# A change to a kernel

A Trainium2 kernel in Tile for eight cores. Each change is traced through the code before it is run; then its result is given, and at the end why.

## The inputs

From the reference program:

~~~python
D_MODEL = 1024
BATCH = 1
SEQ = 512
DEPTH = 2
MEM_LEN = 256
MIX_WIDTH = D_MODEL
A_WIDTH = MIX_WIDTH // 2
HGRN_HEAD_DIM = 128
HGRN_HEADS = A_WIDTH // HGRN_HEAD_DIM
HGRN_CHUNK = 64
B_WIDTH = MIX_WIDTH - A_WIDTH
CONV_WIDTH = 31
C_WIDTH = MIX_WIDTH // 2
MOBA_HEAD_DIM = 64
MOBA_HEADS = C_WIDTH // MOBA_HEAD_DIM
MOBA_BLOCK = 256
MOBA_TOPK = 3
MOBA_QCHUNK = 64
D_WIDTH = MIX_WIDTH - C_WIDTH
SGU_CHUNK = 128
SGU_GROUPS = 4
SGU_GROUP_DIM = D_WIDTH // SGU_GROUPS
XA_HEADS = 4
XA_HEAD_DIM = D_MODEL // XA_HEADS
FFN_HIDDEN = ((-(-8 * D_MODEL // 3) + 255) // 256) * 256
EVEN_IN = 4 * A_WIDTH + 2 * B_WIDTH
ODD_IN = 3 * C_WIDTH + 2 * D_WIDTH
N_EVEN = (DEPTH + 1) // 2
N_ODD = DEPTH // 2
EPS = 1e-6
kernel_name = 'hybrid_hgrn2_conv_moba_sgu_trunk'
_first_inputs = setup_float32
_narrow_inputs = setup_float32
~~~

The reference program's inputs, by name, type and shape, before any split over the cores:

~~~text
x: bfloat16 [1, 512, 1024]
mem: bfloat16 [1, 256, 1024]
norm_mix: bfloat16 [2, 1024]
norm_xattn: bfloat16 [2, 1024]
norm_ffn: bfloat16 [2, 1024]
mem_norm: bfloat16 [1024]
final_norm: bfloat16 [1024]
w_in_ab: bfloat16 [1, 1024, 3072]
w_out_ab: bfloat16 [1, 1024, 1024]
hgrn_lower_bounds: bfloat16 [3, 512]
hgrn_out_norm: bfloat16 [1, 512]
conv_dw_w: bfloat16 [1, 31, 512]
conv_dw_b: bfloat16 [1, 512]
conv_ln_g: bfloat16 [1, 512]
conv_ln_b: bfloat16 [1, 512]
w_in_cd: bfloat16 [1, 1024, 2560]
w_out_cd: bfloat16 [1, 1024, 1024]
sgu_ln_g: bfloat16 [1, 512]
sgu_ln_b: bfloat16 [1, 512]
sgu_w: bfloat16 [1, 4, 128, 128]
sgu_b: bfloat16 [1, 4, 128]
xa_wq: bfloat16 [2, 1024, 1024]
xa_wkv: bfloat16 [2, 1024, 2048]
xa_wo: bfloat16 [2, 1024, 1024]
ffn_w_in: bfloat16 [2, 1024, 5632]
ffn_w_out: bfloat16 [2, 2816, 1024]
~~~

## The kernel

This version passes the check below. Parts that the changes do not touch are left out, as marked.

~~~python
import math
from concourse import mybir
import concourse.bass as bass
F32 = mybir.dt.float32
BF = mybir.dt.bfloat16
AF = mybir.ActivationFunctionType
ALU = mybir.AluOpType
AX = mybir.AxisListType
G8 = [list(range(8))]
# ... lines 10 to 16 stand in the diff
def kernel(tc, ins, outs):
    nc = tc.nc
    out = outs[0]
    pid = nc.sync.partition_id()
    h128 = (pid // 2) * 128
    h256 = (pid // 2) * 256
    p64 = pid * 64
# ... lines 24 to 26 left out
    ld = nc.sync.dma_start
    import contextlib
    with contextlib.ExitStack() as es:
        cp = es.enter_context(tc.sbuf_pool(name="consts", bufs=1))
        wp = es.enter_context(tc.sbuf_pool(name="weights", bufs=1))
        bp = es.enter_context(tc.sbuf_pool(name="big", bufs=1))
        tp = es.enter_context(tc.sbuf_pool(name="tmp", bufs=1))
        pm = es.enter_context(tc.psum_pool(name="pmm", bufs=6))
        pt = es.enter_context(tc.psum_pool(name="ptp", bufs=2))
        ET = mybir.EngineType
        es.enter_context(tc.manual_schedule(engines={ET.PE, ET.DVE, ET.Activation, ET.SP}))
        def T(name, dt=F32, n=512):
            if dt == F32:
                return tp.tile([128, 512], F32, tag="fr", name=name, bufs=8)
            return tp.tile([128, 512], BF, tag="br", name=name, bufs=9)
        def mm_ps():
            return pm.tile([128, 512], F32, tag="mm", name="mm")
        def tp_ps():
            return pt.tile([128, 1024], BF, tag="tp", name="tp")
# ... lines 46 to 50 left out
        def after(a, b):
            tc.add_manual_dep(a.ins, b.ins.name, mybir.DependencyInfo(mybir.DependencyClass.Sync, mybir.DependencyReason.DATA), reason="gate")
        def warm(n, w=512):
            if n > 0:
                ps = mm_ps()
                for _ in range(n):
                    nc.tensor.matmul(ps[:, 0:w], wz[:, 0:128], wz[:, 0:w], start=True, stop=True)
        xt = bp.tile([128, 4, 1024], BF, tag="big1", name="xt")
        x_src = ins["x"][0].rearrange("(t p) d -> p t d", p=128)
# ... lines 60 to 66 left out
        rows1 = cp.tile([32, 128], BF, name="rows1")
        nc.vector.memset(rows1[:], 0.0)
        rows2 = cp.tile([64, 128], BF, name="rows2")
        nc.vector.memset(rows2[:], 0.0)
        ones_b = cp.tile([128, 128], BF, name="ones_b")
        nc.gpsimd.memset(ones_b[:], 1.0)
        ident = cp.tile([128, 128], BF, name="ident")
        nc.gpsimd.affine_select(out=ident[:], in_=ones_b[:], pattern=[[-1, 128]], compare_op=ALU.is_equal, fill=0.0, base=0, channel_multiplier=1)
        ld(out=rows1[0:3, :], in_=ins["hgrn_lower_bounds"][:, bass.ds(h128, 128)])
        ld(out=rows1[3:19, 0:64], in_=ins["conv_dw_w"][0, 0:16, bass.ds(p64, 64)])
        ld(out=rows1[3:18, 64:128], in_=ins["conv_dw_w"][0, 16:31, bass.ds(p64, 64)])
        ld(out=rows1[19:20, 64:128], in_=ins["conv_dw_b"][:, bass.ds(p64, 64)])
        ld(out=rows1[20:28, :], in_=ins["mem_norm"].rearrange("(c p) -> c p", p=128))
        W0 = wp.tile([128, 8, 512], BF, tag="Win", name="W0")
        w0s = ins["w_in_ab"][0].rearrange("(c p) n -> p c n", p=128)
        ld(out=W0[:, :, 0:128], in_=w0s[:, :, bass.ds(h128 + 512, 128)])
        memt = tp.tile([128, 1024], BF, name="memt")
        ld(out=memt[:], in_=ins["mem"][0, bass.ds(mh128, 128), :])
        for k, o in ((0, 1024), (1, 2560), (2, 1536), (3, 2048)):
            ld(out=W0[:, :, 256 + 64 * k:320 + 64 * k], in_=w0s[:, :, bass.ds(p64 + o, 64)])
        ld(out=W0[:, :, 128:256], in_=w0s[:, :, bass.ds(h128, 128)])
        def load_kq(l, gate=None):
            w = {}
            w["k"] = wp.tile([128, 8, 256], BF, tag="xk", name="xk", bufs=2)
            d = ld(out=w["k"][:], in_=ins["xa_wkv"][l].rearrange("(c p) n -> p c n", p=128)[:, :, bass.ds(h256, 256)])
            if gate is not None:
                after(d, gate)
            w["q"] = wp.tile([128, 8, 256], BF, tag="xq", name="xq", bufs=2)
            ld(out=w["q"][:], in_=ins["xa_wq"][l].rearrange("(c p) n -> p c n", p=128)[:, :, bass.ds(h256, 256)])
            return w
        def load_v(l, w):
            w["v"] = wp.tile([128, 8, 256], BF, tag="xv", name="xv")
            ld(out=w["v"][:], in_=ins["xa_wkv"][l].rearrange("(c p) n -> p c n", p=128)[:, :, bass.ds(h256 + 1024, 256)])
        def load_xo(l, w):
            w["o"] = wp.tile([128, 2, 1024], BF, tag="xo", name="xo")
            ld(out=w["o"][:], in_=ins["xa_wo"][l, bass.ds(h256, 256), :].rearrange("(t p) n -> p t n", p=128))
        def load_wout(src, gate=None):
            w = wp.tile([128, 8, 1024], BF, tag="WO", name="WO")
            s = src.rearrange("(w r p) n -> w p r n", w=2, r=8)
            for k in range(2):
                a = ld(out=w[k * 64:k * 64 + 64, :, :], in_=s[k])
# ... lines 108 to 113 stand in the diff
            if gate is not None:
                after(d, gate)
            return t
        def load_ffn_out(l, gate=None):
            f = wp.tile([128, 3, 1024], BF, tag="WF", name="WF")
            d = ld(out=f[:, 0:2, :], in_=ins["ffn_w_out"][l, bass.ds(p352, 256), :].rearrange("(t p) n -> p t n", p=128))
            if gate is not None:
                after(d, gate)
            ld(out=f[0:96, 2, :], in_=ins["ffn_w_out"][l, bass.ds(p352 + 256, 96), :])
            return f
        def mid_loads():
            ld(out=rows2[0:16, :], in_=ins["norm_xattn"].rearrange("l (c p) -> (l c) p", p=128))
            ld(out=rows2[16:32, :], in_=ins["norm_ffn"].rearrange("l (c p) -> (l c) p", p=128))
            ld(out=rows2[32:40, 0:64], in_=ins["hgrn_out_norm"][0].rearrange("(c p) -> c p", p=64))
            ld(out=rows2[32:40, 64:128], in_=ins["conv_ln_g"][0].rearrange("(c p) -> c p", p=64))
            ld(out=rows2[40:48, 64:128], in_=ins["conv_ln_b"][0].rearrange("(c p) -> c p", p=64))
            ld(out=rows2[48:49, 64:128], in_=ins["sgu_ln_g"][:, bass.ds(p64, 64)])
        hold = {}
        mid_loads()
        xw = load_kq(0)
        load_v(0, xw)
        load_xo(0, xw)
        WOl = load_wout(ins["w_out_ab"][0])
        xo = cp.tile([128, 512], BF, name="xo_res")
        for hf in range(2):
            ld(out=xo[hf * 64:hf * 64 + 64, :], in_=ins["x"][0, bass.ds(p64, 64), hf * 512:hf * 512 + 512])
        mhalf = cp.tile([128, 8], F32, name="mhalf")
        nc.gpsimd.memset(mhalf[:], -0.5)
        cmask = cp.tile([128, 128], BF, name="cmask")
        nc.gpsimd.affine_select(out=cmask[:], in_=ones_b[:], pattern=[[1, 128]], compare_op=ALU.is_ge, fill=0.0, base=0, channel_multiplier=-1)
        nc.gpsimd.memset(cmask[0:64, 64:128], 0.0)
        CX = cp.tile([128, 528], BF, name="CX")
# ... lines 146 to 156 left out
        bd = cp.tile([128, 64], BF, name="bd")
        nc.gpsimd.memset(bd[0:64, :], 1.0 / 128)
        nc.gpsimd.memset(bd[64:128, :], 1.0 / 512)
        epst = cp.tile([128, 1], F32, name="epst")
# ... lines 161 to 169 left out
        identf = cp.tile([128, 128], F32, name="identf")
# ... lines 171 to 176 left out
        def rsqrt(o, ms):
            return nc.gpsimd.tensor_tensor(out=o, in0=ms, in1=mhalf[0:ms.shape[0], 0:ms.shape[1]], op=ALU.pow)
        cols = cp.tile([128, 64], F32, name="cols")
        gcol = lambda a: cols[:, a:a + 8]
        RBm = cp.tile([128, 128], F32, name="RBm")
        mT = cp.tile([128, 8, 128], BF, name="mT")
        def pre_qT(w, d, ps):
            for c in range(8):
                nc.tensor.transpose(ps[:, c * 128:c * 128 + 128], w["q"][:, c, d * 128:d * 128 + 128], ident[:])
            return ps
        def pre_q(w, d, wqT):
            ps = pre_qT(w, d, tp_ps())
            if d == 0:
                nc.scalar.copy(wqT[:, d, :], ps[:])
            else:
                nc.vector.tensor_copy(wqT[:, d, :], ps[:])
        def pre_kv_mm(w, j):
            ps = mm_ps()
            for d in range(2):
                for c in range(8):
                    nc.tensor.matmul(ps[:, d * 128:d * 128 + 128], w["kv"[j]][:, c, d * 128:d * 128 + 128], mT[:, c, :], start=(c == 0), stop=(c == 7))
            return ps
        def pre_kv_ev(ps, j, kvT):
            nc.vector.tensor_tensor(out=kvT[:, 2 * j:2 * j + 2, :], in0=ps[:, 0:256].rearrange("p (a m) -> p a m", a=2),
                                    in1=RBm[:].unsqueeze(1).to_broadcast([128, 2, 128]), op=ALU.mult)
        def pre_kv(w, j, kvT):
            pre_kv_ev(pre_kv_mm(w, j), j, kvT)
        def pre_A_mm(q, wqT, kvT):
            ps = mm_ps()
            for c4 in range(4):
                c = q * 4 + c4
                for d in range(2):
                    nc.tensor.matmul(ps[:, c4 * 128:c4 * 128 + 128], wqT[:, d, c * 128:c * 128 + 128], kvT[:, d, :], start=(d == 0), stop=(d == 1))
            return ps
        def pre_A_ev(ps, q, l, A):
            nc.vector.tensor_tensor(out=A[:, q * 4:q * 4 + 4, :], in0=ps[:].rearrange("p (c m) -> p c m", c=4),
                                    in1=cols[:, l * 8 + q * 4:4 + l * 8 + q * 4].unsqueeze(2).to_broadcast([128, 4, 128]), op=ALU.mult)
        def pre_A(l, wqT, kvT):
            A = tp.tile([128, 8, 128], BF, tag="Aloc", name="Aloc")
            for q in range(2):
                pre_A_ev(pre_A_mm(q, wqT, kvT), q, l, A)
            return A
        def send_A(A):
            Aall = bp.tile([128, 8, 8, 128], BF, tag="Aall", name="Aall")
            coll(Aall[:], A[:], stream="A", repeat="R p c m -> S p R c m")
            return Aall
        def pre_B_mm(w, kvT):
            pss = []
            for q in range(2):
                ps = mm_ps()
                for d in range(2):
                    nc.tensor.matmul(ps[:], kvT[:, 2 + d, :], w["o"][:, d, q * 512:q * 512 + 512], start=(d == 0), stop=(d == 1))
                pss.append(ps)
            return pss
        def pre_B_ev(pss):
            B = tp.tile([128, 1024], BF, tag="Bloc", name="Bloc")
            nc.scalar.copy(B[:, 0:512], pss[0][:])
            nc.scalar.copy(B[:, 512:1024], pss[1][:])
            return B
        def pre_B(w, kvT):
            return pre_B_ev(pre_B_mm(w, kvT))
        def send_B(B):
            Ball = bp.tile([128, 8, 1024], BF, tag="Ball", name="Ball")
            coll(Ball[:], B[:], stream="B", repeat="R p f -> S p R f")
            return Ball
        warm(8)
        colA = cp.tile([128, 16], F32, name="colA")
# ... lines 244 to 247 left out
        for k in range(2):
            for t in range(4):
                src = xt[:, t, k * 512:k * 512 + 512]
# ... lines 251 to 256 left out
        def proj(W, lo, M, rhs, ps=None, pos=0, cs=range(8)):
# ... lines 258 to 343 left out
        GBx = cp.tile([128, 16, 64], BF, name="GBx")
# ... lines 345 to 354 left out
        wqT = tp.tile([128, 2, 1024], BF, tag="wqT", name="wqT")
        wq_ps = [pre_qT(xw, 0, pm.tile([128, 1024], BF, tag="mm", name="wqp0"))]
# ... lines 357 to 386 left out
        nc.vector.tensor_tensor_scan(out=Ub[:], data0=D0[:], data1=psK[:, 0:448], initial=0.0, op0=ALU.mult, op1=ALU.add)
        q2 = T("q2", BF)
        nc.gpsimd.tensor_tensor(out=q2[:, 64:512].rearrange("p (n t) -> p n t", t=64), in0=qin[:, 64:512].rearrange("p (n t) -> p n t", t=64),
                                in1=ep3[:, 0:7, 63:64].to_broadcast([128, 7, 64]), op=ALU.mult)
        nc.scalar.copy(RBm[:], prm[:, 0:128])
        nc.scalar.copy(wqT[:, 0, :], wq_ps[0][:])
        conv(range(0, 6))
        psA = mm_ps()
        for b in range(4):
            sl = slice(b * 128, b * 128 + 128)
            nc.tensor.matmul(psA[:, sl], kin[:, sl], qin[:, sl], start=True, stop=True)
        attT = T("attT", BF)
        nc.vector.tensor_tensor(out=attT[:].rearrange("p (b t) -> p b t", b=4), in0=psA[:].rearrange("p (b t) -> p b t", b=4),
                                in1=cmask[:].unsqueeze(1).to_broadcast([128, 4, 128]), op=ALU.mult)
        conv(range(6, 16))
        psO = mm_ps()
        U3 = Ub[:].rearrange("p (e n) -> p e n", n=7)
        for b in range(4):
            for h in range(2):
                nc.tensor.matmul(psO[0:64, b * 128:b * 128 + 128], vz[:, 2 * b + h, :], attT[:, b * 128:b * 128 + 128], start=(b == 0 and h == 0), stop=False, skip_group_check=True)
        for n in range(1, 8):
            nc.tensor.matmul(psO[0:64, n * 64:n * 64 + 64], U3[:, :, n - 1], q2[:, n * 64:n * 64 + 64], start=False, stop=(n == 7), skip_group_check=True)
        SA = T("SA", BF)
        tcv = T("tcv")
        nc.scalar.activation(tcv[0:64, :], psC[64:128, :], AF.Identity, bias=cols1[64:128, 19:20], scale=0.5)
        nc.vector.scalar_tensor_tensor(out=SA[64:128, :], in0=psC[0:64, :], scalar=0.5, in1=tcv[0:64, :], op0=ALU.mult, op1=ALU.add)
        nc.scalar.copy(SA[0:64, :], psO[0:64, :])
# ... lines 414 to 416 left out
        o_sg = nc.vector.scalar_tensor_tensor(out=SG[0:64, :], in0=tg[0:64, :], scalar=1.0, in1=ga[0:64, :], op0=ALU.add, op1=ALU.mult)
        xw1 = load_kq(1, o_sg)
        FACT = cp.tile([128, 8, 64], BF, name="FACT")
        coll(FACT[0:64, :, :], SG[0:64, :], stream="g", rearrange="R p (S t) -> S p R t")
        def hl_mm(lhsT, rhs):
            pss = [mm_ps(), mm_ps()]
            def mm(q, lo, hi):
                for c in range(lo, hi):
                    for hf in range(2):
                        nc.tensor.matmul(pss[q][hf * 64:hf * 64 + 64, 0:256], lhsT(c), rhs(c, hf * 512 + q * 256), start=(c == 0), stop=(c == 7))
            return pss, mm
        def stats(h, q, ss):
# ... lines 429 to 435 stand in the diff
            rsqrt(ss[:, 3:4], ss[:, 2:3])
            return ss[:, 3:4]
        def new_ss():
            return tp.tile([128, 8], F32, tag="nst", name="nst", bufs=3)
        def t_piece(h, q, name, gain=None):
            ps = tp_ps()
# ... lines 442 to 444 left out
            src = ps[:, 0:256].rearrange("p (c h t) -> p h c t", c=2, h=2)
            dst = o[:].rearrange("p (h c) t -> p h c t", h=2)
            if gain is None:
                hold["ghT"] = nc.vector.tensor_copy(dst, src)
            else:
                g = gain.rearrange("p (h c) -> p h c", h=2)[:, :, 2 * q:2 * q + 2]
                hold["ghT"] = nc.vector.tensor_tensor(out=dst, in0=src, in1=g.unsqueeze(3).to_broadcast([128, 2, 2, 64]), op=ALU.mult)
            return o
# ... lines 453 to 470 stand in the diff
            mm(1, 5, 8)
            nc.vector.tensor_tensor(out=h1[:, sls[1]], in0=pss[1][:, 0:256], in1=xres[:, sls[1]], op=ALU.add)
            stats(h1, 1, ss)
            ps = mm_ps()
            for i, c in enumerate(KORD):
                q, k = kslot(c)
                if i == 4:
                    hTs.append(t_piece(h1, 1, "hTx"))
                    rs = rstd(ss, 256.0)
                if i < 4:
                    for hf in range(2):
                        nc.tensor.matmul(ps[hf * 64:hf * 64 + 64, :], hTs[q][:, k, :], Aall[:, hf * 4:hf * 4 + 4, c, :], start=(i == 0), stop=False, skip_group_check=True)
            for e in range(2):
                for i in range(4, 8):
                    c = KORD[i]
# ... lines 486 to 492 stand in the diff
            for k in range(2):
                nc.vector.reduce_max(sms[k][:, 0:1], ps[:, sls[k]], axis=AX.X)
                nc.vector.tensor_scalar(sms[k][:, 1:2], sms[k][:, 0:1], rs, -1.0, op0=ALU.mult, op1=ALU.mult)
            for k in range(2):
                nc.scalar.activation(E[:, sls[k]], ps[:, sls[k]], AF.Exp, bias=sms[k][:, 1:2], scale=rs, accum_out=sms[2 + k][:, 0:1])
            for q in range(2):
                nc.vector.tensor_tensor(out=x1[:, sls[q]], in0=pss[q][:, 0:256], in1=xres[:, sls[q]], op=ALU.add)
            PT = tp.tile([128, 8, 64], BF, tag="PT", name="PT")
            pps = []
            for k in range(2):
                nc.vector.reciprocal(sms[4 + k][:, 0:1], sms[2 + k][:, 0:1])
                nc.vector.tensor_scalar_mul(P[:, sls[k]], E[:, sls[k]], sms[4 + k][:, 0:1])
                pps.append(tp_ps())
                for c in range(2):
# ... lines 507 to 516 stand in the diff
            h = T("h2", BF)
            ss = new_ss()
            def add(o, q):
                sl = slice(q * 256, q * 256 + 256)
                if scale is None:
                    nc.vector.tensor_tensor(out=o[:, sl], in0=pss[q][:, 0:256], in1=xin[:, sl], op=ALU.add)
                else:
# ... lines 524 to 529 stand in the diff
                    stats(h, q, ss)
                    if q == 0 and split:
                        mm(1, 0, split)
                    hT = t_piece(h, q, "hTf", gain)
                    if q == 0:
                        if mid is not None:
                            mid()
                        mm(1, split, 8)
                    incs.append(cc.remote_dma_broadcast_einops(HT[q][:], hT[:], remote_sem=cc.sems[q], repeat="R p k t -> S p k R t"))
                rs = rstd(ss)
                for q in range(2):
                    cc.wait_inc(cc.sems[q], incs[q], acquire=[HT[q][:]])
            if fill is not None:
                fill()
            else:
                warm(WARM_F)
            for q in range(2):
                add(xout, q)
            def late():
                pr = mm_ps()
                nc.tensor.matmul(pr[:, 0:64], rs[0:64].to_broadcast([64, 128]), identf[0:64, 0:64], start=True, stop=True)
                nc.vector.tensor_copy(rbl[:, 64:65], rs)
# ... lines 552 to 558 stand in the diff
            pa = [None] * 3
            pg = [None] * 3
            for j in range(3):
                pa[j] = mm_ps()
                pg[j] = mm_ps()
            def half(p, W, j, i0):
                for i in range(i0, i0 + 4):
                    c = KORD[i]
                    nc.tensor.matmul(p[0:Ms[j], :], W[:, c, j * 128:j * 128 + Ms[j]], rhs(c), start=(i == 0), stop=(i == 7))
# ... lines 568 to 574 stand in the diff
                half(pa[j], WA, j, 4)
            RBf = RBt[:, :, 0:64]
            v3 = lambda a: a.rearrange("p (r t) -> p r t", r=8)
            u = [None] * 3
            gate = None
            for j in range(3):
                M = Ms[j]
                za = T("za")
                d = nc.vector.tensor_mul(v3(za[0:M, :]), v3(pa[j][0:M, :]), RBf[0:M])
                gate = gate or d
                ta = T("ta")
                nc.scalar.activation(ta[0:M, :], za[0:M, :], AF.Tanh, scale=0.5)
                u[j] = T("u")
                nc.vector.scalar_tensor_tensor(out=u[j][0:M, :], in0=ta[0:M, :], scalar=1.0, in1=za[0:M, :], op0=ALU.add, op1=ALU.mult)
            for j in range(3):
                M = Ms[j]
                half(pg[j], WG, j, 0)
                half(pg[j], WG, j, 4)
# ... lines 593 to 596 left out
            with tc.collective(replica_groups=G8, shared_outs=[rtile[:]], sems=2, stream="a2a") as cc:
                incs = []
                for q in range(2):
                    part = ptile[:, q]
                    pp = [mm_ps() for _ in range(5)]
                    def mmj(s, js):
                        for j in js:
                            for hf in range(2):
                                nc.tensor.matmul(pp[4 if s == 7 else s // 2][hf * 64:hf * 64 + 64, (s % 2 if s < 7 else 0) * 256:(s % 2 if s < 7 else 0) * 256 + 256], act[0:Ms[j], j, s * 64:s * 64 + 64],
                                                 WF[0:Ms[j], j, hf * 512 + q * 256:hf * 512 + q * 256 + 256], start=(j == 0 and (q == 1 or s % 2 == 0 or s == 7)), stop=(j == 2), skip_group_check=True)
                    def evac(s):
                        if s == 6:
                            nc.scalar.copy(part[:, 6, :], pp[3][:, 0:256])
                        elif s == 7:
                            nc.vector.tensor_copy(part[:, 7, :], pp[4][:, 0:256])
                        elif s % 2 == 1:
# ... lines 613 to 619 stand in the diff
                        for s in range(8):
                            mmj(s, (0, 1))
                    for s in range(8):
                        mmj(s, (2,) if q == 0 else (0, 1, 2))
                        evac(s)
                    incs.append(cc.remote_dma_broadcast_einops(recv[q], part, remote_sem=cc.sems[q], rearrange="R p S f -> S p R f"))
                for q in range(2):
                    cc.wait_inc(cc.sems[q], incs[q], acquire=[recv[q]])
            pss = [mm_ps(), mm_ps()]
            def mm(q, lo, hi):
                for r in range(lo, hi):
                    nc.tensor.matmul(pss[q][:, 0:256], ident[:], recv[q][:, r, :], start=(r == 0), stop=(r == 7))
            return pss, mm
        kvT = tp.tile([128, 4, 128], BF, tag="kvT", name="kvT")
        pre_kv(xw, 0, kvT)
        wqp = pre_qT(xw, 1, pm.tile([128, 1024], BF, tag="mm", name="wqp"))
        nc.vector.tensor_copy(wqT[:, 1, :], wqp[:])
        psm = mm_ps()
        for r in range(8):
# ... lines 639 to 706 stand in the diff
            w1s = ins["w_in_cd"][0].rearrange("(c p) n -> p c n", p=128)
            for k, o in enumerate((p64, p64 + 512, p64 + 1536, p64 + 2048, oth64 + 2048, p64 + 1024)):
# ... lines 709 to 728 stand in the diff
        pu = mm_ps()
        pq = mm_ps()
        pk = mm_ps()
        def zv_half(i0):
            for t in range(4):
                o = pz[t // 2][:, (t % 2) * 192:(t % 2) * 192 + 192]
                for i in range(i0, i0 + 4):
                    c = KORD[i]
                    nc.tensor.matmul(o, r1(c)[:, 2 * t:2 * t + 2, :], W1[:, c, 192:384], start=(i == 0 and t % 2 == 0), stop=(i == 7), skip_group_check=True)
# ... lines 738 to 740 left out
                o = (i % 2) * 64
                nc.tensor.matmul(pu[o:o + 64, :], W1[:, c, 128:192], r1(c), start=(i < 2), stop=(i >= 6))
        def qk_all():
            for i, c in enumerate(KORD):
                nc.tensor.matmul(pq[0:64, :], W1[:, c, 0:64], r1(c), start=(i == 0), stop=(i == 7))
                nc.tensor.matmul(pk[64:128, :], W1[:, c, 64:128], r1(c), start=(i == 0), stop=(i == 7))
# ... lines 747 to 765 stand in the diff
        zg = T("zg")[:].rearrange("p (t n) -> p t n", t=4)
        psl = {}
        def logits(i):
            N = (i + 1) * 128
            psl[i] = mm_ps()
            nc.tensor.matmul(psl[i][:, 0:N], qT[0:64, i * 128:i * 128 + 128], kT[0:64, 0:N], start=True, stop=False)
            nc.tensor.matmul(psl[i][:, N - 128:N], ident[:], negm[:], start=False, stop=True)
        uc = T("uc")
        nc.scalar.copy(uc[64:128, :], pu[0:64, :])
        us = T("us")
        nc.vector.tensor_tensor(out=us[64:128, :], in0=pu[64:128, :], in1=uc[64:128, :], op=ALU.add)
        uz = T("uz")
        nc.vector.tensor_tensor(out=v3(uz[64:128, :]), in0=v3(us[64:128, :]), in1=RB1f[64:128], op=ALU.mult)
        ug = T("ug")
        nc.scalar.activation(ug[64:128, :], uz[64:128, :], AF.Gelu)
# ... lines 781 to 786 stand in the diff
        zr = tp.tile([128, 8], F32, name="zr")
# ... lines 788 to 804 stand in the diff
            logits(i)
        def rowmax(i):
            nc.vector.reduce_max(sm4[:, i:i + 1], psl[i][:, 0:(i + 1) * 128], axis=AX.X)
            nc.vector.tensor_scalar(sm4[:, 4 + i:5 + i], sm4[:, i:i + 1], RC[:, 4 + i:5 + i], -1.0, op0=ALU.mult, op1=ALU.mult)
        Es = {}
        def expo(i):
            N = (i + 1) * 128
            Es[i] = T(f"Ea{i}")[:, 0:N]
            nc.scalar.activation(Es[i], psl[i][:, 0:N], AF.Exp, bias=sm4[:, 4 + i:5 + i], scale=RC[:, 4 + i:5 + i], accum_out=sm4[:, 8 + i:9 + i])
        psOo = mm_ps()
        Ps = {}
        def norm(i):
            N = (i + 1) * 128
            nc.vector.reciprocal(sm4[:, 12 + i:13 + i], sm4[:, 8 + i:9 + i])
            Ps[i] = T(f"Pa{i}", BF)[:, 0:N]
            nc.vector.tensor_scalar_mul(Ps[i], Es[i], sm4[:, 12 + i:13 + i])
        def tr(i):
            N = (i + 1) * 128
            ps = tp_ps()
# ... lines 824 to 837 stand in the diff
            expo(i)
            if i == 1:
                norm(3)
        PTs = {3: tr(3)}
# ... lines 842 to 863 stand in the diff
        for q in range(2):
            sl = slice(q * 256, q * 256 + 256)
            mm(q, 0, 8)
            nc.vector.scalar_tensor_tensor(out=x4[:, sl], in0=pss[q][:, 0:256], scalar=rs, in1=x2[:, sl], op0=ALU.mult, op1=ALU.add)
            stats(x4, q, ss)
        rs = rstd(ss)
        y = tp.tile([128, 512], BF, name="y")
        nc.vector.scalar_tensor_tensor(out=y[:], in0=x4[:], scalar=rs, in1=gF[:], op0=ALU.mult, op1=ALU.mult)
# ... lines 872 to 875 left out
~~~

## The check

Each version is built for the chip and then run in the instruction-level simulator with its race detector on. The run must end, and the outputs must be finite and agree with the reference within bounds. A version can fail by a data race, a semaphore race, a deadlock, NaN or inf, wrong values, a read of memory that it has not written, or a refusal by the build. The simulator fills memory that was never written with NaN and refuses most reads of bytes that still belong to an earlier tile. Tile gives a tile its slot at its first write; tiles of one tag take their slots in the order in which the code first writes them, while other ready work may be reordered; a deadlock over slots is found when the kernel is built.

## Change 1, to the kernel above

~~~diff
--- before.py
+++ after.py
@@ -10,7 +10,9 @@
 EPS = 1e-6
 WARM_S = 9
 WARM_L = 2
-WARM_M = 4
+WARM_M0 = 2
+WARM_M1 = 3
+WARM_F0 = 3
 WARM_F = 6
 def input_shard_spec():
     return {}
@@ -108,6 +110,16 @@
                 if k == 0 and gate is not None:
                     after(a, gate)
             return w
+        def load_wout_cut(src):
+            w = wp.tile([128, 8, 1024], BF, tag="WO", name="WO")
+            s = src.rearrange("(w r p) n -> w p r n", w=2, r=8)
+            def piece(k, g, gate=None):
+                a = ld(out=w[k * 64:k * 64 + 64, g * 4:g * 4 + 4, :], in_=s[k][:, g * 4:g * 4 + 4, :])
+                if gate is not None:
+                    after(a, gate)
+            for k, g in ((0, 0), (0, 1), (1, 0)):
+                piece(k, g)
+            return w, lambda gate: piece(1, 1, gate)
         def load_ffn_half(l, name, off, gate=None):
             t = wp.tile([128, 8, 352], BF, tag=name, name=name)
             d = ld(out=t[:], in_=ins["ffn_w_in"][l].rearrange("(c p) n -> p c n", p=128)[:, :, bass.ds(p352 + off, 352)])
@@ -429,7 +441,7 @@
             junk = tp.tile([128, 512], BF, tag="junk", name="junk2")
             nc.scalar.activation(junk[:, 0:256], h[:, q * 256:q * 256 + 256], AF.Square, scale=1.0 / 32, accum_out=ss[:, q:q + 1])
         def rstd(ss, k=1.0):
-            ps = mm_ps()
+            ps = pt.tile([128, 512], F32, tag="tp", name="tpf")
             for q in range(2):
                 nc.tensor.matmul(ps[:, 0:1], pair[:], ss[:, q:q + 1], start=(q == 0), stop=(q == 1))
             nc.vector.tensor_scalar(ss[:, 2:3], ps[:, 0:1], EPS, k, op0=ALU.add, op1=ALU.mult)
@@ -453,18 +465,14 @@
         def kslot(c):
             return (c % 4) // 2, (c // 4) * 2 + c % 2
         KORD = [0, 1, 4, 5, 2, 3, 6, 7]
-        def xattn(l, mixT, xres, WOl, Aall, Ball, gain, load=False, fill=None):
+        def xattn(l, mixT, xres, WOl, Aall, Ball, gain, gap=None, fill=None):
             ss = new_ss()
             h1 = T("h1", BF)
             x1 = tp.tile([128, 512], F32, tag="x1", name="x1")
             pss, mm = hl_mm(lambda c: mixT[:, c, :], lambda c, o: WOl[:, c, o:o + 256])
             sls = [slice(0, 256), slice(256, 512)]
             mm(0, 0, 8)
-            g_h1 = nc.vector.tensor_tensor(out=h1[:, sls[0]], in0=pss[0][:, 0:256], in1=xres[:, sls[0]], op=ALU.add)
-            if load:
-                hold["WA1"] = load_ffn_half(1, "WA", 0, g_h1)
-                hold["WG1"] = load_ffn_half(1, "WG", 2816)
-                hold["WF1"] = load_ffn_out(1)
+            nc.vector.tensor_tensor(out=h1[:, sls[0]], in0=pss[0][:, 0:256], in1=xres[:, sls[0]], op=ALU.add)
             stats(h1, 0, ss)
             mm(1, 0, 5)
             hTs = [t_piece(h1, 0, "hTx")]
@@ -486,7 +494,10 @@
                     q, k = kslot(c)
                     for hf in range(2):
                         nc.tensor.matmul(ps[hf * 64:hf * 64 + 64, e * 256:e * 256 + 256], hTs[q][:, k, :], Aall[:, hf * 4 + 2 * e:hf * 4 + 2 * e + 2, c, :], start=False, stop=(i == 7), skip_group_check=True)
-            warm(WARM_S)
+            if gap is None:
+                warm(WARM_S)
+            else:
+                gap_ev = gap()
             sms = [tp.tile([128, 16], F32, tag="sm", name="sm", bufs=6) for _ in range(6)]
             E = T("E")
             P = T("P", BF)
@@ -507,10 +518,12 @@
                     nc.tensor.transpose(pps[k][:, c * 128:c * 128 + 128], P[:, k * 256 + c * 128:k * 256 + c * 128 + 128], ident[:])
             for k in range(2):
                 nc.vector.tensor_copy(PT[:].rearrange("p (h a c) t -> p a h c t", h=2, a=2)[:, k], pps[k][:, 0:256].rearrange("p (c h t) -> p h c t", c=2, h=2))
+            if gap is not None:
+                gap_ev()
             pss, mm = hl_mm(lambda c: PT[:, KORD[c], :], lambda c, o: Ball[:, KORD[c], o:o + 256])
             x2 = tp.tile([128, 512], F32, tag="x2", name="x2")
-            return finish(pss, mm, 5, x1, x2, gain, None, None, fill)
-        def finish(pss, mm, split, xin, xout, gain, scale, mid=None, fill=None):
+            return finish(pss, mm, 5, x1, x2, gain, None, None, None, fill)
+        def finish(pss, mm, split, xin, xout, gain, scale, pre=None, mid=None, fill=None):
             HT = [bp.tile([128, 4, 8, 64], BF, tag=f"HT{q}", name=f"HT{q}") for q in range(2)]
             RBt = bp.tile([128, 8, 65], F32, tag="RBt", name="RBt")
             rbl = tp.tile([128, 65], F32, tag="rbl", name="rbl")
@@ -524,6 +537,8 @@
                     nc.vector.scalar_tensor_tensor(out=o[:, sl], in0=pss[q][:, 0:256], scalar=scale, in1=xin[:, sl], op0=ALU.mult, op1=ALU.add)
             with tc.collective(replica_groups=G8, shared_outs=[HT[0][:], HT[1][:]], sems=2, stream="ag") as cc:
                 mm(0, 0, 8)
+                if pre is not None:
+                    pre()
                 incs = []
                 for q in range(2):
                     add(h, q)
@@ -552,7 +567,7 @@
                 hold["grb"] = nc.vector.tensor_copy(rbl[:, 0:64], pr[:, 0:64])
                 coll(RBt[:], rbl[:], stream="rb", repeat="R p t -> S p R t")
             return HT, RBt, late, rs, xout
-        def ffn(HT, RBt, late, WA, wg, wf, gate2=None):
+        def ffn(HT, RBt, late, WA, wg, wf, tail=None):
             rhs = lambda c: HT[kslot(c)[0]][:, kslot(c)[1], :, :]
             Ms = (128, 128, 96)
             act = tp.tile([128, 3, 512], BF, tag="act", name="act")
@@ -568,7 +583,7 @@
             WG = wg()
             for j in range(3):
                 half(pa[j], WA, j, 0)
-                if j == 1:
+                if j == 0:
                     late()
                     WF = wf(hold["grb"])
             for j in range(3):
@@ -613,7 +628,9 @@
                             k = s // 2
                             dst = part[:, 2 * k:2 * k + 2, :].rearrange("p s f -> p (s f)")
                             if k % 2 == 0:
-                                nc.scalar.copy(dst, pp[k][:])
+                                d = nc.scalar.copy(dst, pp[k][:])
+                                if q == 0 and s == 5 and tail is not None:
+                                    tail(d)
                             else:
                                 nc.vector.tensor_copy(dst, pp[k][:])
                     if q == 0:
@@ -639,68 +656,85 @@
             nc.tensor.matmul(psm[64:128, 0:64], bd[64:128, :], M0[64:128, r, :], start=(r == 0), stop=(r == 7))
         sqh = tp.tile([128, 8, 64], BF, name="sqh")
         nc.scalar.activation(sqh[0:64], M0[0:64], AF.Square)
+        F1 = tp.tile([64, 8, 64], BF, name="F1")
+        nc.gpsimd.tensor_tensor(out=F1[:], in0=FACT[0:64], in1=GBx[0:64, 0:8, :], op=ALU.mult)
         bc = lambda a: a.unsqueeze(1).to_broadcast([64, 8, 64])
         t1 = tp.tile([128, 8, 64], BF, name="t1")
         nc.vector.tensor_tensor(out=t1[64:128], in0=M0[64:128], in1=bc(psm[64:128, 0:64]), op=ALU.subtract)
         nc.vector.tensor_tensor(out=sqh[64:128], in0=t1[64:128], in1=t1[64:128], op=ALU.mult)
         Al = tp.tile([128, 8, 128], BF, tag="Aloc", name="Aloc")
         a0 = pre_A_mm(0, wqT, kvT)
+        hrs = tp.tile([128, 8], F32, name="hrs")
         psh = mm_ps()
-        sq4 = sqh[:].rearrange("p (h e) t -> p h e t", e=2)
-        for e in range(2):
-            nc.tensor.matmul(psh[0:64, 0:256], bd[0:64, :], sq4[0:64, :, e, :], start=(e == 0), stop=(e == 1))
-        a1 = pre_A_mm(1, wqT, kvT)
+        for h in range(4):
+            p0 = (h // 2) * 64
+            for e in range(2):
+                nc.tensor.matmul(psh[p0:p0 + 64, h % 2:h % 2 + 1], sqh[0:64, 2 * h + e, :], bd[0:64, 0:1], start=(e == 0), stop=(e == 1))
+        nc.vector.tensor_scalar_add(hrs[:, 0:2], psh[:, 0:2], EPS)
+        rsqrt(hrs[:, 4:6], hrs[:, 0:2])
         psv = mm_ps()
         for r in range(8):
-            nc.tensor.matmul(psv[64:128, 0:64], bd[64:128, :], sqh[64:128, r, :], start=(r == 0), stop=(r == 7))
-        lnv = tp.tile([128, 256], F32, name="lnv")
-        rsv = tp.tile([128, 256], BF, name="rsv")
-        for p, ps, n in ((slice(0, 64), psh, 256), (slice(64, 128), psv, 64)):
-            nc.scalar.activation(lnv[p, 0:n], ps[p, 0:n], AF.Ln, bias=epst[p, 0:1])
-            nc.scalar.activation(rsv[p, 0:n], lnv[p, 0:n], AF.Exp, scale=-0.5)
-        nc.scalar.preload_act_table_set("exp_and_others")
+            nc.tensor.matmul(psv[64:128, 0:1], sqh[64:128, r, :], bd[64:128, 0:1], start=(r == 0), stop=(r == 7))
+        nc.vector.tensor_scalar_add(hrs[64:128, 2:3], psv[64:128, 0:1], EPS)
+        nc.gpsimd.tensor_tensor(out=hrs[64:128, 6:7], in0=hrs[64:128, 2:3], in1=mhalf[64:128, 0:1], op=ALU.pow)
         nc.vector.tensor_tensor(out=t1[64:128], in0=t1[64:128], in1=GBx[64:128, 0:8, :], op=ALU.mult)
-        pre_A_ev(a0, 0, 0, Al)
+        a1 = pre_A_mm(1, wqT, kvT)
+        for c in range(4):
+            nc.scalar.activation(Al[:, c, :], a0[:, c * 128:c * 128 + 128], AF.Copy, scale=cols[:, c:c + 1])
         pre_A_ev(a1, 1, 0, Al)
         Aall = send_A(Al)
+        rsv = tp.tile([128, 256], BF, name="rsv")
+        psr = [mm_ps(), mm_ps()]
+        psw = psr[1]
+        for h in range(4):
+            p0 = (h // 2) * 64
+            nc.tensor.matmul(psr[h // 2][0:64, h * 64:h * 64 + 64], hrs[p0:p0 + 64, 4 + h % 2:5 + h % 2].to_broadcast([64, 64]), identf[p0:p0 + 64, p0:p0 + 64], start=True, stop=True)
+        nc.scalar.copy(rsv[0:64, 0:128], psr[0][0:64, 0:128])
+        nc.tensor.matmul(psw[64:128, 0:64], hrs[64:128, 6:7].to_broadcast([64, 64]), identf[64:128, 64:128], start=True, stop=True)
+        nc.vector.tensor_copy(rsv[64:128, 0:64], psw[64:128, 0:64])
+        nc.scalar.copy(rsv[0:64, 128:256], psw[0:64, 128:256])
         kps = pre_kv_mm(xw, 1)
         u2 = T("u2", BF)[:].rearrange("p (r t) -> p r t", r=8)
         nc.vector.tensor_tensor(out=u2[64:128], in0=t1[64:128], in1=bc(rsv[64:128, 0:64]), op=ALU.mult)
         nc.vector.tensor_tensor(out=u2[64:128], in0=u2[64:128], in1=GBx[64:128, 8:16, :], op=ALU.add)
-        pre_kv_ev(kps, 1, kvT)
         mixT = tp.tile([128, 8, 64], BF, tag="mixT", name="mixT")
         th = T("th")[:].rearrange("p (r t) -> p r t", r=8)
         nc.scalar.activation(th[64:128], u2[64:128], AF.Tanh)
-        Bl = pre_B(xw, kvT)
-        Ball = send_B(Bl)
-        warm(WARM_M)
-        F1 = tp.tile([64, 8, 64], BF, name="F1")
-        nc.vector.tensor_tensor(out=F1[:], in0=FACT[0:64], in1=GBx[0:64, 0:8, :], op=ALU.mult)
         nc.vector.tensor_tensor(out=t1[0:64], in0=M0[0:64], in1=F1[:], op=ALU.mult)
         for e in range(2):
             v4 = lambda a: a.rearrange("p (h e) t -> p h e t", e=2)[:, :, e, :]
             nc.vector.tensor_tensor(out=v4(mixT[0:64]), in0=v4(t1[0:64]), in1=rsv[0:64, :].rearrange("p (h t) -> p h t", h=4), op=ALU.mult)
         o_mix = nc.vector.scalar_tensor_tensor(out=mixT[64:128], in0=th[64:128], scalar=1.0, in1=u2[64:128], op0=ALU.add, op1=ALU.mult)
+        pre_kv_ev(kps, 1, kvT)
+        pB = pre_B_mm(xw, kvT)
+        Bl = pre_B_ev(pB)
+        Ball = send_B(Bl)
+        warm(WARM_M0)
         WA = load_ffn_half(0, "WA", 0, o_mix)
-        load_v(1, xw1)
         kvT1 = tp.tile([128, 4, 128], BF, tag="kvT", name="kvT1")
         wqT1 = tp.tile([128, 2, 1024], BF, tag="wqT", name="wqT1")
-        def fill0():
-            pre_kv(xw1, 0, kvT1)
-            pre_q(xw1, 0, wqT1)
-            pre_q(xw1, 1, wqT1)
-        HT, RBt, late, rs, x2 = xattn(0, mixT, xo, WOl, Aall, Ball, gcol(16), fill=fill0)
+        def gap0():
+            kp = pre_kv_mm(xw1, 0)
+            qp = [pre_qT(xw1, d, pm.tile([128, 1024], BF, tag="mm", name="wqp1")) for d in range(2)]
+            def ev():
+                for d in range(2):
+                    nc.scalar.copy(wqT1[:, d, :], qp[d][:])
+                pre_kv_ev(kp, 0, kvT1)
+            return ev
+        HT, RBt, late, rs, x2 = xattn(0, mixT, xo, WOl, Aall, Ball, gcol(16), gap=gap0, fill=lambda: warm(WARM_F0))
         nc.scalar.preload_act_table_set("gelu_and_others")
         wsT = cp.tile([128, 128], BF, name="wsT")
-        bias = cp.tile([128, 128], F32, name="sgbias")
+        gBr = cp.tile([128, 64], BF, name="gBr")
         sgw = tp.tile([128, 128], BF, name="sgw")
         bB = cp.tile([128, 64], BF, name="bB")
         sb_row = cp.tile([1, 128], BF, name="sb_row")
         gF = cp.tile([128, 512], BF, name="gF")
         def loads1(gate):
             WF = load_ffn_out(0, gate)
+            load_v(1, xw1)
             load_xo(1, xw1)
             load_w1()
+            hold["WO1"], hold["WO1_tail"] = load_wout_cut(ins["w_out_cd"][0])
             return WF
         def load_w1():
             W1 = wp.tile([128, 8, 384], BF, tag="Win", name="W1")
@@ -709,20 +743,26 @@
                 ld(out=W1[:, :, k * 64:k * 64 + 64], in_=w1s[:, :, bass.ds(o, 64)])
             hold["W1"] = W1
             ld(out=sgw[:], in_=ins["sgu_w"][0, bass.ds(pid // 2, 1), :, :].rearrange("a t s -> (a t) s"))
+            ld(out=gBr[:], in_=ins["sgu_ln_g"][0, bass.ds(p64, 64)].partition_broadcast(128))
             ld(out=bB[:], in_=ins["sgu_ln_b"][0, bass.ds(p64, 64)].partition_broadcast(128))
             ld(out=sb_row[:], in_=ins["sgu_b"][0, bass.ds(pid // 2, 1), :])
             for hf in range(2):
                 ld(out=gF[hf * 64:hf * 64 + 64, :], in_=ins["final_norm"][hf * 512:hf * 512 + 512].partition_broadcast(64))
+        pA = []
+        def pre():
+            pA.extend(pre_A_mm(q, wqT1, kvT1) for q in range(2))
+        A1l = tp.tile([128, 8, 128], BF, tag="Aloc", name="Aloc")
         def mid():
+            pre_A_ev(pA[0], 0, 1, A1l)
             pre_kv(xw1, 1, kvT1)
             wps = tp_ps()
             nc.tensor.transpose(wps[:, 0:128], sgw[:], ident[:])
             nc.vector.tensor_tensor(out=wsT[:], in0=wps[:, 0:128], in1=triu[:], op=ALU.mult)
-        pss, mm = ffn(HT, RBt, late, WA, lambda: load_ffn_half(0, "WG", 2816, hold["ghT"]), loads1)
+            pre_A_ev(pA[1], 1, 1, A1l)
+        pss, mm = ffn(HT, RBt, late, WA, lambda: load_ffn_half(0, "WG", 2816, hold["ghT"]), loads1, tail=lambda d: hold["WO1_tail"](d))
         x3 = tp.tile([128, 512], F32, tag="x3", name="x3")
-        HT1, RB1, late, _, x3 = finish(pss, mm, 0, x2, x3, colA[:, 8:16], rs, mid, lambda: None)
+        HT1, RB1, late, _, x3 = finish(pss, mm, 0, x2, x3, colA[:, 8:16], rs, pre, mid, lambda: None)
         W1 = hold["W1"]
-        A1l = pre_A(1, wqT1, kvT1)
         r1 = lambda c: HT1[kslot(c)[0]][:, kslot(c)[1], :, :]
         RB1f = RB1[:, :, 0:64]
         pz = [mm_ps(), mm_ps()]
@@ -747,19 +787,17 @@
         u_half(0)
         late()
         A1 = send_A(A1l)
+        B1 = send_B(pre_B(xw1, kvT1))
         zv_half(0)
         u_half(4)
         zv_half(4)
         qk_all()
         RC = tp.tile([128, 8], F32, name="RC")
         for k in range(2):
-            g_rc = nc.vector.tensor_copy(RC[k * 64:k * 64 + 64, 0:4], RB1[k * 64:k * 64 + 64, k:8:2, 64])
+            nc.vector.tensor_copy(RC[k * 64:k * 64 + 64, 0:4], RB1[k * 64:k * 64 + 64, k:8:2, 64])
         nc.vector.tensor_scalar_mul(RC[:, 4:8], RC[:, 0:4], 0.125)
-        WOl = load_wout(ins["w_out_cd"][0], g_rc)
+        WOl = hold["WO1"]
         v3 = lambda a: a.rearrange("p (r t) -> p r t", r=8)
-        psb = mm_ps()
-        nc.tensor.matmul(psb[64:128, 0:128], bB[:], wsT[:], start=True, stop=False)
-        nc.tensor.matmul(psb[64:128, 0:128], ones_b[0:1, 0:64], sb_row[:], start=False, stop=True)
         qT = T("qT", BF)
         kT = T("kT", BF)
         vt = tp.tile([128, 4, 64], BF, name="vt")
@@ -781,6 +819,7 @@
         for t in range(4):
             src = pz[t // 2][:, (t % 2) * 192:(t % 2) * 192 + 192]
             nc.scalar.activation(zg[:, t, :], src[:, 0:128], AF.Gelu, scale=RC[:, t:t + 1])
+        nc.scalar.copy(qT[0:64, :], pq[0:64, :])
         nc.scalar.preload_act_table_set("exp_and_others")
         bst = tp.tile([128, 4, 6], F32, name="bst")
         mv = tp.tile([128, 4, 2], F32, name="mv")
@@ -788,17 +827,17 @@
         zh = tp.tile([128, 4, 64], BF, name="zh")
         for t in range(4):
             nc.vector.bn_stats(bst[:, t, :], zg[:, t, :])
+        nc.vector.tensor_tensor(out=v3(kT[0:64, :]), in0=v3(pk[64:128, :]), in1=RB1f[64:128], op=ALU.mult)
         for t in range(4):
             nc.vector.bn_aggr(mv[:, t, :], bst[:, t, :])
         nc.vector.tensor_scalar_add(zr[:, 0:4].unsqueeze(2), mv[:, :, 1:2], EPS)
         rsqrt(zr[:, 4:8], zr[:, 0:4])
         for t in range(4):
             nc.gpsimd.tensor_scalar(zh[:, t, :], zg[:, t, 0:64], mv[:, t, 0:1], zr[:, 4 + t:5 + t], op0=ALU.subtract, op1=ALU.mult)
+        nc.gpsimd.tensor_tensor(out=zh[:], in0=zh[:], in1=gBr[:].unsqueeze(1).to_broadcast([128, 4, 64]), op=ALU.mult)
         for k in range(2):
             src = pz[k][:, 0:384].rearrange("p (t n) -> p t n", t=2)[:, :, 128:192]
             nc.vector.tensor_tensor(out=vt[:, 2 * k:2 * k + 2, :], in0=src, in1=RC[:, 2 * k:2 * k + 2].unsqueeze(2).to_broadcast([128, 2, 64]), op=ALU.mult)
-        nc.scalar.copy(qT[0:64, :], pq[0:64, :])
-        nc.vector.tensor_tensor(out=v3(kT[0:64, :]), in0=v3(pk[64:128, :]), in1=RB1f[64:128], op=ALU.mult)
         sm4 = tp.tile([128, 16], F32, name="sm4")
         IO = (3, 2, 1, 0)
         for i in IO:
@@ -824,14 +863,18 @@
             for kb in range(i + 1):
                 nc.tensor.transpose(ps[:, kb * 128:kb * 128 + 128], Ps[i][:, kb * 128:kb * 128 + 128], ident[:])
             PTk = T(f"PTa{i}", BF)[:, 0:N]
-            nc.scalar.copy(PTk, ps[:, 0:N])
+            if i % 2:
+                nc.scalar.copy(PTk, ps[:, 0:N])
+            else:
+                nc.vector.tensor_copy(PTk, ps[:, 0:N])
             return PTk
         def pv(i, PTk):
             for kb in range(i + 1):
                 nc.tensor.matmul(psOo[0:64, i * 128:i * 128 + 128], vt[:, kb, :], PTk[:, kb * 128:kb * 128 + 128], start=(kb == 0), stop=(kb == i), skip_group_check=True)
         psM = mm_ps()
-        for t in range(4):
-            nc.tensor.matmul(psM[64:128, t * 128:t * 128 + 128], zh[:, t, :], wsT[:], start=True, stop=True)
+        pM4 = psM[64:128, :].rearrange("p (t s) -> p t s", t=4)
+        nc.tensor.matmul(pM4, bB[:], wsT[:].unsqueeze(1).to_broadcast([128, 4, 128]), start=True, stop=False, skip_group_check=True)
+        nc.tensor.matmul(pM4, ones_b[0:1, 0:64], sb_row[:].unsqueeze(1).to_broadcast([1, 4, 128]), start=False, stop=False, skip_group_check=True)
         warm(WARM_L)
         for i in IO:
             rowmax(i)
@@ -842,22 +885,23 @@
         for i in IO[1:]:
             norm(i)
             PTs[i] = tr(i)
+            if i == 2:
+                for t in range(4):
+                    nc.tensor.matmul(psM[64:128, t * 128:t * 128 + 128], zh[:, t, :], wsT[:], start=False, stop=(t == 3), skip_group_check=True)
             pv(i + 1, PTs[i + 1])
-        nc.vector.tensor_copy(bias[64:128, :], psb[64:128, 0:128])
         pv(0, PTs[0])
         SA1 = tp.tile([128, 512], BF, name="SA1")
-        nc.scalar.copy(SA1[0:64, :], psOo[0:64, :])
-        mx = T("mx")
-        nc.vector.scalar_tensor_tensor(out=mx[64:128, :].rearrange("p (t s) -> p t s", t=4), in0=psM[64:128, :].rearrange("p (t s) -> p t s", t=4),
-                                       scalar=cols[64:128, 48:49], in1=bias[64:128, :].unsqueeze(1).to_broadcast([64, 4, 128]), op0=ALU.mult, op1=ALU.add)
-        nc.vector.tensor_mul(SA1[64:128, :], mx[64:128, :], ug[64:128, :])
+        nc.vector.tensor_tensor(out=SA1[64:128, :], in0=psM[64:128, :], in1=ug[64:128, :], op=ALU.mult)
+        o_sa = nc.scalar.copy(SA1[0:64, :], psOo[0:64, :])
+        hold["WA1"] = load_ffn_half(1, "WA", 0, o_sa)
+        hold["WG1"] = load_ffn_half(1, "WG", 2816)
+        hold["WF1"] = load_ffn_out(1)
         M1 = tp.tile([128, 8, 64], BF, name="M1")
         coll(M1[:], SA1[:], stream="mix", rearrange="R p (S t) -> S p R t")
-        B1 = send_B(pre_B(xw1, kvT1))
-        warm(WARM_M)
+        warm(WARM_M1)
         def loads2(gate):
             return hold["WF1"]
-        HT, RBt, late, rs, x2 = xattn(1, M1, x3, WOl, A1, B1, gcol(24), load=True)
+        HT, RBt, late, rs, x2 = xattn(1, M1, x3, WOl, A1, B1, gcol(24))
         pss, mm = ffn(HT, RBt, late, hold["WA1"], lambda: hold["WG1"], loads2)
         x4 = tp.tile([128, 512], F32, tag="x1", name="x4")
         ss = new_ss()
~~~

### Trace

1. Hunks in order.
- `WARM_M` splits into `WARM_M0`, `WARM_M1`, and `WARM_F0` is new.
- `load_wout_cut` writes tag "WO" in four pieces, the last through a closure.
- `rstd` moves from tag "mm" (6 banks) to "tp" (2 banks).
- `xattn` loses `load`, gains `gap`; `finish` gains `pre`; `ffn` gains `tail`, and calls `late()` at j==0.
- The layer 0 mix section replaces the Ln/Exp rsqrt with `hrs`, `psh`, `psv`, `psr`; `F1` moves to GpSimd; `pre_kv_ev` and `pre_B` move later.
- `fill0` becomes `gap0`; `load_v(1)` moves to `loads1`; `pre`/`mid` take over layer 1's A.
- `B1` is sent earlier; `gBr` is new; `psb`, `bias`, `mx`, `lnv` go; `psM` becomes one accumulation; the loads of WA1/WG1/WF1 move after `o_sa`.

2. Are all of WO's bytes written? `s[k]` is [64, 8, 1024]. The pieces (0,0), (0,1), (1,0) are issued at once and (1,1) by `tail`. Rows 0–63 and 64–127, r 0–3 and 4–7 are all covered. Is `hold["WO1_tail"]` set in time? `WF = wf(hold["grb"])` runs `loads1` at j==0 of the pa loop; `tail(d)` runs in `evac(5)` at q==0, where k=2 is even, so the branch is reached once. Readers are in `xattn(1)`, later in code. The WO slot waits on layer 0's `WOl` matmuls, which precede on PE. No SP wait points forward.

3. `late()` at j==0: `hold["grb"]` is set inside `late()` before `wf` reads it. The mm tiles are pa0, pr, pa1, pa2, then pg0–2; pr is read by a DVE copy traced with it, so at pg2 there are 6 live at most.

4. Argument positions. The call `finish(pss, mm, 5, x1, x2, gain, None, None, None, fill)` gives scale, pre, mid = None, then fill. The other gives `rs, pre, mid, lambda: None`. Both match the new signature.

5. Does `gap0` overfill "mm"? Live at the gap: `pss[0]`, `pss[1]` (read only by the later `x1` adds), the logits `ps`, then kp, qp0, qp1. That is exactly 6. The preceding `rstd` would have been a seventh only if still unread; it now sits in "tp". Between `gap()` and `gap_ev()` only `tp_ps()` is used for `pps`. The next `hl_mm` writes after the `x1` adds, the exponentials and `gap_ev` in code order, so every release precedes. The "tp" tag holds 2: the rstd tile is read at once by `tensor_scalar`, and `pps` takes two after that. [128,512] fp32 is 2048 bytes, the same bank size as [128,1024] bf16.

6. Does `hrs` hold the right statistic? For h=0..3, `psh[p0:p0+64, h%2]` sums `sqh[0:64, 2h+e, :]` against 1/128 over e: the mean over 128 dims, token on partition. h=0 → (0, col 0), h=1 → (0, col 1), h=2 → (64, col 0), h=3 → (64, col 1). h=1's start clears the bits of quadrants 0–1, after h=0's group has ended; the Trainium skill's PSUM page says data stays. All of `psh[:, 0:2]` is written before `tensor_scalar_add` reads it. `hrs[:,4:6]` is filled on 128 partitions; `mhalf` is [128,8], so the slice fits. Variance: column 2 to column 6, partitions 64–127.

7. The transposing-back matmul: lhsT = `hrs[p0:p0+64, 4+h%2]` broadcast, rhs = `identf[p0.., p0..]`, so out[m,t] = hrs[t]. h=2 uses p0=64, column 4, and lands in `psr[1][0:64, 128:192]`. Is one bank written from two row tiles? psr[0] takes only row tile 0 (h=0,1); psr[1] takes h=2,3 and `psw`, all from partitions 64–127. One row tile per bank closes the hazard in the PSUM page's rule on different row tiles. ACT reads `psw[0:64]` and DVE `psw[64:128]`, different quadrants, and Tile orders the pair as well. `rsv[0:64]` gets 0:128 and 128:256, `rsv[64:128]` 0:64: every byte later read is written.

8. mm slots in that section: psm, a0, psh, psv, a1, psr0, psr1, kps, pB0, pB1. By psr0, psm, psh and psv already have their DVE reads traced; `a0` and `a1` are read before `send_A`. kps lives until `pre_kv_ev`, before pB0. No point holds more than 6.

9. `Al[:, c, :]` by ACT with `scale=cols[:, c:c+1]`: this equals `pre_A_ev` for l=0, q=0, columns 0–3. An ACTIVATE takes a [128,1] scale. `F1` on GpSimd reads SBUF only (`FACT`, `GBx`), both written earlier in code.

10. Layer 1's A: `pre` reads `kvT1[:, 0:2]` and `wqT1`, both written by `gap_ev`. `mid` evacuates pA[0] and pA[1] and writes `kvT1[:, 2:4]` from `xw1["v"]`, a key set in `loads1`, which ran inside `ffn` before `finish`. Live mm: pss[0], pA0, pA1, kv, then pss[1]; below 6. "Aloc" reuse waits for layer 0's send.

11. `B1` needs `kvT1[:, 2:4]` (mid) and `xw1["o"]` (`loads1`): present. With pu it holds 3 banks, freed by ACT copies before pz, pq, pk (5 with pu). Ball's old contents are read in layer 0's `xattn`. Could a peer's write arrive during that reading? The body of `coll` is left out; the output is declared to the collective and A1 already reuses its slot at this point, but the deciding lines are unseen.

12. `psM`: the first matmul, start=True, covers [64:128, 512 columns]; the K=1 matmul adds `sb_row`; the zh matmuls with start=False add in each 128-column piece, their bits set by the first. No other start touches this bank. The sum is (zh·g)ᵀ·wsT + bBᵀ·wsT + b. Earlier the gain was per channel on `cols[64:128, 48]`; `gBr` carries the same `sgu_ln_g` slice along zh's channel axis. This is equal apart from rounding. `SA1[64:128]` has one PSUM input. Banks: four psl, psM and warm make 6, with pq, pk, pz already evacuated; psOo is first written after warm and psl[3] are released.

13. `tr` on DVE for even i waits for PE transposes of a `Ps[i]` that DVE wrote just before; no cycle. zh waits GpSimd only. `load_ffn_half(1)` into WA, gated on `o_sa`, and the WG and WF loads issued behind it reuse WA/WG/WF after ffn 0's reads. SBUF shrinks (lnv, sgbias gone; gBr 128 bytes and hrs come).

14. No fault follows from the printed lines. The riskiest new accesses are the exact fill of six banks in `gap0`, closed by `rstd`'s move to "tp", and the mixed `psr` banks, closed by `psr[h // 2]`. The forecast is a pass, with a small residue on the unseen collective.

Verdict before the run: it passes the check (chance of passing: 84 in 100).

### Result

The version passed the check.

## Why change 1 passed

A near version failed with a data race:

~~~text
concourse.bass_interp.WorkerRaceCondition: Worker process crashed during simulation: 1 (exit code 1), 2 (exit code 1), 3 (exit code 1), 4 (exit code 1), 5 (exit code 1), 6 (exit code 1), 7 (exit code 1), 8 (exit code 1)
[cut]
~~~

From that version to this one:

~~~diff
--- before.py
+++ after.py
@@ -685,12 +685,13 @@
         Aall = send_A(Al)
         rsv = tp.tile([128, 256], BF, name="rsv")
-        psr = mm_ps()
+        psr = [mm_ps(), mm_ps()]
+        psw = psr[1]
         for h in range(4):
             p0 = (h // 2) * 64
-            nc.tensor.matmul(psr[0:64, h * 64:h * 64 + 64], hrs[p0:p0 + 64, 4 + h % 2:5 + h % 2].to_broadcast([64, 64]), identf[p0:p0 + 64, p0:p0 + 64], start=True, stop=True)
-        nc.scalar.copy(rsv[0:64, :], psr[0:64, 0:256])
-        psw = mm_ps()
+            nc.tensor.matmul(psr[h // 2][0:64, h * 64:h * 64 + 64], hrs[p0:p0 + 64, 4 + h % 2:5 + h % 2].to_broadcast([64, 64]), identf[p0:p0 + 64, p0:p0 + 64], start=True, stop=True)
+        nc.scalar.copy(rsv[0:64, 0:128], psr[0][0:64, 0:128])
         nc.tensor.matmul(psw[64:128, 0:64], hrs[64:128, 6:7].to_broadcast([64, 64]), identf[64:128, 64:128], start=True, stop=True)
         nc.vector.tensor_copy(rsv[64:128, 0:64], psw[64:128, 0:64])
+        nc.scalar.copy(rsv[0:64, 128:256], psw[0:64, 128:256])
         kps = pre_kv_mm(xw, 1)
         u2 = T("u2", BF)[:].rearrange("p (r t) -> p r t", r=8)
~~~

The likeliest place to break was the transpose-back of `hrs`, where four K=64 matmuls take operands from two partition ranges. With `p0 = (h // 2) * 64`, h=0 and h=1 read partitions 0–63, and h=2 and h=3 read 64–127, so they use two row tiles.

The near version sent all four into one tile, `psr[0:64, h * 64:h * 64 + 64]`: one bank, same output partitions 0–63. The Trainium skill's PSUM page says different row tiles may not access one bank at the same time and that software must keep them apart. Tile leaves two TensorE instructions to queue order. Disjoint columns do not help.

The run ended with `WorkerRaceCondition` in workers 1 to 8. The message is cut and names no pair; the pair is likely h=1 against h=2, the first adjacent matmuls that change row tile.

`psr = [mm_ps(), mm_ps()]` with `psr[h // 2]` gives each row tile its own bank. The matmul into `psw = psr[1]` also reads `hrs[64:128, 6:7]` and `identf[64:128, 64:128]`, so that bank still sees only rows 64–127. The split of the `rsv[0:64]` copy follows from the two banks. The rule comes from the skill page; the message only reports a race.

On a chip. No chip run of this version is shown, and a pass in the simulator leaves that open.

The trace in hindsight. The forecast was right. Step 7 decided it: it asked "Is one bank written from two row tiles?" and closed it with one row tile per bank; step 14 names `psr[h // 2]`, the line the near version lacks.

Step 11 is false in "it holds 3 banks, freed by ACT copies": the ACT copies free two, `pss[0]` and `pss[1]` of `pre_B`; `pu` stays until `uc` and `us` are written from it.

Step 13 is false in "zh waits GpSimd only": its ops also read `zg` from ACT, `mv` from DVE and `gBr` from a DMA.

Step 5 is false in "read only by the later `x1` adds": the `h1` adds read `pss[0]` and `pss[1]` too, earlier in the code. The `x1` adds are the last readers, so the count of six stands.

Step 9 rests on left-out lines for the writes of `GBx`. Step 11 left `coll` open; the pass settles that doubt for the simulator.

To carry over. When a loop of small-K matmuls is added, list the start partition of each stationary and moving operand beside the PSUM bank and quadrant written, and check that no bank and quadrant gets matmuls from two different row tiles of one tiling mode without a wait or an explicit drain between them, disjoint columns or not.
